# A change to a kernel

A Trainium2 kernel in Tile for eight cores. Each change is traced through the code before it is run; then its result is given, and at the end why.

## The inputs

From the reference program:

~~~python
D_MODEL = 2048
BATCH = 1
SEQ = 256
DEPTH = 1
MIX_WIDTH = D_MODEL
ATTN_WIDTH = MIX_WIDTH // 2
N_ATTN_HEADS = 8
HEAD_DIM = ATTN_WIDTH // N_ATTN_HEADS
ROT_DIM = HEAD_DIM // 4
ROPE_THETA = 500000.0
MOBA_BLOCK = 256
MOBA_TOPK = 3
Q_CHUNK = 32
REC_WIDTH = MIX_WIDTH - ATTN_WIDTH
N_REC_BLOCKS = 16
REC_BLOCK_DIM = REC_WIDTH // N_REC_BLOCKS
CONV_WIDTH = 4
RGLRU_C = 8.0
IN_COLS = 3 * ATTN_WIDTH + 2 * REC_WIDTH
D_FF = ((8 * D_MODEL // 3 + 127) // 128) * 128
FFN_HALF = 0.5
EPS = 1e-6
kernel_name = "macaron_moba_rglru_hybrid_layer"
_drawn_inputs = setup_float32
def setup_float32(seed: int = 0) -> dict:
    key = jax.random.key(0)
    ks = jax.random.split(key, 32)
    f32 = jnp.float32
    L = DEPTH
    def nrm(k, shape, scale):
        return jax.random.normal(k, shape, f32) * scale
    def gain(k, n):
        return 1.0 + 0.05 * jax.random.normal(k, (L, n), f32)
    a0 = jax.random.uniform(ks[13], (L, REC_WIDTH), f32, 0.9, 0.999)
    return {
        "x": nrm(ks[0], (BATCH, SEQ, D_MODEL), 1.0),
        "ffn1_pre_g": gain(ks[1], D_MODEL),
        "ffn1_w_gate_up": nrm(ks[2], (L, D_MODEL, 2 * D_FF), D_MODEL ** -0.5),
        "ffn1_w_down": nrm(ks[3], (L, D_FF, D_MODEL), D_FF ** -0.5),
        "ffn1_post_g": gain(ks[4], D_MODEL),
        "mix_pre_g": gain(ks[5], D_MODEL),
        "w_in": nrm(ks[6], (L, D_MODEL, IN_COLS), D_MODEL ** -0.5),
        "conv_w": nrm(ks[7], (L, CONV_WIDTH, REC_WIDTH), CONV_WIDTH ** -0.5),
        "conv_b": nrm(ks[8], (L, REC_WIDTH), 0.01),
        "rg_w_a": nrm(ks[9], (L, N_REC_BLOCKS, REC_BLOCK_DIM, REC_BLOCK_DIM), REC_BLOCK_DIM ** -0.5),
        "rg_b_a": nrm(ks[10], (L, REC_WIDTH), 0.01),
        "rg_w_x": nrm(ks[11], (L, N_REC_BLOCKS, REC_BLOCK_DIM, REC_BLOCK_DIM), REC_BLOCK_DIM ** -0.5),
        "rg_b_x": nrm(ks[12], (L, REC_WIDTH), 0.01),
        "rg_lambda": jnp.log(a0) - jnp.log1p(-a0),
        "attn_out_g": gain(ks[14], ATTN_WIDTH),
        "rec_out_g": gain(ks[15], REC_WIDTH),
        "w_out": nrm(ks[16], (L, MIX_WIDTH, D_MODEL), MIX_WIDTH ** -0.5),
        "mix_post_g": gain(ks[17], D_MODEL),
        "ffn2_pre_g": gain(ks[18], D_MODEL),
        "ffn2_w_gate_up": nrm(ks[19], (L, D_MODEL, 2 * D_FF), D_MODEL ** -0.5),
        "ffn2_w_down": nrm(ks[20], (L, D_FF, D_MODEL), D_FF ** -0.5),
        "ffn2_post_g": gain(ks[21], D_MODEL),
    }
def setup_float32(seed=0):
    import zlib
    import numpy as np
    out = dict(_drawn_inputs(seed))
    spreads = {}
    factors = {'conv_b': 3.109, 'rg_b_a': 42.243, 'rg_b_x': 26.089, 'ffn2_post_g': 3.493}
    for name, (base, spread) in spreads.items():
        noise = np.random.default_rng([zlib.crc32(name.encode()), seed]).standard_normal(out[name].shape)
        drawn = base * np.exp(spread * noise) if base else spread * noise
        out[name] = __import__('jax').numpy.asarray(drawn.astype(out[name].dtype))
    for name, factor in factors.items():
        out[name] = (out[name] * factor).astype(out[name].dtype)
    return out
def setup_inputs():
    return {k: jnp.asarray(v).astype(jnp.bfloat16) for k, v in setup_float32(0).items()}
~~~

## The kernel

This version passes the check below.

~~~python
import numpy as np
import ml_dtypes
from contextlib import ExitStack
import concourse.bass as bass
from concourse import mybir
C8 = ("core_a", "core_b", "hbm")
BF = mybir.dt.bfloat16
F32 = mybir.dt.float32
I32 = mybir.dt.int32
ACT = mybir.ActivationFunctionType
ALU = mybir.AluOpType
AX = mybir.AxisListType
ENG = mybir.EngineType
EPS = 1e-6
GROUPS = [list(range(8))]
def input_shard_spec():
    return {
        "ffn1_w_down": (None, C8, None),
        "ffn2_w_down": (None, C8, None),
        "w_out": (None, None, C8),
        "conv_w": (None, None, C8),
        "conv_b": (None, C8),
        "rg_w_a": (None, C8, None, None),
        "rg_b_a": (None, C8),
        "rg_w_x": (None, C8, None, None),
        "rg_b_x": (None, C8),
        "rg_lambda": (None, C8),
        "attn_out_g": (None, C8),
        "rec_out_g": (None, C8),
    }
def _consts():
    cb = np.zeros((128, 576), np.float32)
    cb[:, 0:128] = 1.0 / 2048
    q = np.arange(128)
    cb[:, 128:256] = np.where(q[None, :] > q[:, None], -1e30, 0.0)
    for m in range(16):
        cb[m + 16, 256 + m] = -1.0
        cb[m, 256 + 16 + m] = 1.0
    for p in range(128):
        cb[p, 288 + p % 16] = 1.0
        cb[p, 304 + 8 * (p % 16) + 7] = 1.0
    for c in range(8):
        cb[c, 440 + c:568:8] = 1.0
    cb[:, 570:572] = 1.0 / 1024
    cs = np.zeros((32, 512), np.float32)
    inv = 500000.0 ** (-np.arange(0, 32, 2, dtype=np.float32) / np.float32(32))
    ang = np.arange(256, dtype=np.float32)[None, :] * inv.astype(np.float32)[:, None]
    cs[:, 0:256] = np.concatenate([np.cos(ang), np.cos(ang)], 0)
    cs[:, 256:512] = np.concatenate([np.sin(ang), np.sin(ang)], 0)
    t = np.arange(128) // 8
    ct = ((t[:, None] == t[None, :]) / 2048.0).astype(np.float32)
    return cb.astype(ml_dtypes.bfloat16), cs, ct
def kernel(tc, ins, outs):
    nc = tc.nc
    V, S, T, G, Y = nc.vector, nc.scalar, nc.tensor, nc.gpsimd, nc.sync
    pid = nc.sync.partition_id()
    cb_np, cs_np, ct_np = _consts()
    cb_d = nc.inline_tensor(cb_np, name="cbf16")
    cs_d = nc.inline_tensor(cs_np, name="cossin")
    ct_d = nc.inline_tensor(ct_np, name="ctok")
    with ExitStack() as es:
        es.enter_context(tc.manual_schedule(engines={ENG.PE, ENG.Activation, ENG.DVE, ENG.Pool}))
        wp = es.enter_context(tc.sbuf_pool(name="wts", bufs=1))
        cp = es.enter_context(tc.sbuf_pool(name="cst", bufs=1))
        ap = es.enter_context(tc.sbuf_pool(name="act", bufs=1))
        sp = es.enter_context(tc.sbuf_pool(name="scr", bufs=2))
        pp = es.enter_context(tc.psum_pool(name="ps", bufs=1))
        ep = tc.alloc_tile_pool(name="early", bufs=1)
        def bank(tag, dt=F32):
            return pp.tile([128, 512 if dt == F32 else 1024], dt, tag=tag, bufs=3, name="bk" + tag)
        def sbank(dt=F32):
            return pp.tile([128, 512 if dt == F32 else 1024], dt, tag="s", bufs=2, name="sbk")
        dmas = []
        def wload(out, in_, depth=3):
            d = Y.dma_start(out, in_)
            if len(dmas) >= depth:
                tc.add_manual_dep(
                    d.ins, dmas[-depth].ins.name,
                    mybir.DependencyInfo(mybir.DependencyClass.Sync, mybir.DependencyReason.DATA),
                    reason="few loads in flight",
                )
            dmas.append(d)
            return d
        def lnexp_tables():
            S.add_instruction(mybir.InstLoadActFuncSet(name=nc.get_next_instruction_name(), ins=[], outs=[], act_func_set_id=6))
        vec = lambda n: ins[n].rearrange("o (k p) -> (o k) p", p=128)
        lnexp_tables()
        ident = cp.tile([128, 128], BF, name="ident")
        G.memset(ident[:], 0.0)
        G.affine_select(ident[:], ident[:], pattern=[[-1, 128]], compare_op=ALU.not_equal, fill=1.0, base=0, channel_multiplier=1)
        warm = ep.tile([128, 512], BF, name="warm")
        V.memset(warm[:], 0.0)
        epst = cp.tile([128, 1], F32, name="epst")
        V.memset(epst[:], EPS)
        dumt = cp.tile([128, 1], F32, name="dumt")
        onef = cp.tile([128, 128], F32, name="onef")
        V.memset(onef[:], 1.0)
        def touch(f):
            S.activation(dumt[:], epst[:], f)
        xt = [ep.tile([128, 2048], BF, tag="xt", bufs=2, name="xt") for h in range(2)]
        x0 = ins["x"][0]
        vg = cp.tile([16, 128], BF, name="vg1")
        Y.dma_start(xt[0][:, 0:1024], x0[0:128, 0:1024])
        Y.dma_start(vg[:], vec("ffn1_pre_g"))
        Y.dma_start(xt[0][:, 1024:2048], x0[0:128, 1024:2048])
        GU = {1: [], 2: []}
        def load_gu(n, k):
            W = ins[f"ffn{n}_w_gate_up"][0].rearrange("(k p) (t c) -> p k t c", p=128, t=2)
            wt = wp.tile([128, 1440], BF, tag="wgu", bufs=16, name="wgu")
            w = wt[:, 0:1376].rearrange("p (t c) -> p t c", t=2)
            if n == 1:
                wload(w, W[:, k, :, bass.ds(pid * 688, 688)])
            else:
                for t in range(2):
                    wload(w[:, t], W[:, k, t, bass.ds(pid * 688, 688)], 3)
            GU[n].append(wt)
        def tail_gu(n, k):
            w = GU[n][k]
            (V if n == 1 else G).tensor_copy(w[:, 1376:1440], w[:, 624:688])
        wd = [wp.tile([128, 5, 512], BF, name=f"wd{c}") for c in range(4)]
        wdt = wp.tile([64, 2048], BF, name="wdt")
        V.memset(wdt[0:16, :], 0.0)
        def load_d(n):
            W = ins[f"ffn{n}_w_down"][0]
            wload(wdt[16:64, :], W[640:688, :])
            for c in range(4):
                for j0, j1 in ((0, 3), (3, 5)):
                    wload(wd[c][:, j0:j1], W[128 * j0:128 * j1, 512 * c:512 * c + 512].rearrange("(j p) f -> p j f", p=128))
        xo = ep.tile([32, 2048], BF, name="xo")
        load_gu(1, 0)
        wload(xt[1][:], x0[128:256, :])
        for k in range(1, 16):
            load_gu(1, k)
        load_d(1)
        for h in range(2):
            Y.dma_start(xo[16 * h:16 * h + 16, :], x0[bass.ds(pid * 16 + 128 * h, 16), :])
        win = [wp.tile([128, 16, 128], BF, name=f"win{s}") for s in range(5)]
        WI = ins["w_in"][0].rearrange("(k p) (s c) -> p k s c", p=128, s=5)
        for s in (3, 0, 1, 4, 2):
            for b in range(4):
                wload(win[s][:, 4 * b:4 * b + 4], WI[:, 4 * b:4 * b + 4, s, bass.ds(pid * 128, 128)])
        wout = wp.tile([128, 16, 256], BF, name="wout")
        WO = ins["w_out"][0].rearrange("(k p) c -> p k c", p=128)
        for b in range(4):
            wload(wout[:, 4 * b:4 * b + 4], WO[:, 4 * b:4 * b + 4])
        cb = cp.tile([128, 576], BF, name="cb")
        cs = cp.tile([32, 512], F32, name="cs")
        ct = cp.tile([128, 128], F32, name="ct")
        par = cp.tile([128, 128], BF, name="par")
        G.memset(par[:], 0.0)
        wab = cp.tile([128, 2, 128], BF, name="wab")
        G.memset(wab[:], 0.0)
        for i, n in enumerate(["ffn1_post_g", "mix_pre_g", "mix_post_g", "ffn2_pre_g"]):
            G.dma_start(par[16 * i:16 * i + 16, :], vec(n))
        G.dma_start(par[80:84, :], ins["conv_w"][0])
        for i, n in enumerate(["conv_b", "rg_b_a", "rg_b_x", "rg_lambda", "attn_out_g", "rec_out_g"]):
            G.dma_start(par[84 + i:85 + i, :], ins[n][:, :])
        G.dma_start(cb[:], cb_d[:, :])
        for i, n in enumerate(["rg_w_a", "rg_w_x"]):
            for b in range(2):
                G.dma_start(wab[64 * b:64 * b + 64, i, 64 * b:64 * b + 64], ins[n][0, b])
        G.dma_start(cs[:], cs_d[:, :])
        G.dma_start(ct[:], ct_d[:, :])
        gf8 = cp.tile([8, 256], BF, name="gf8")
        G.dma_start(gf8[:], ins["ffn2_post_g"].rearrange("o (c f) -> (o c) f", c=8))
        ones = cb[:, 0:128]
        mask = cb[:, 128:256]
        rotm = cb[0:32, 256:288]
        sel = cb[:, 288:304]
        spread = lambda c: cb[:, 311 - c:439 - c]
        rep8 = cb[0:8, 440:568]
        onec = cb[:, 570:572]
        def two(shape, dt, name):
            return [ap.tile(shape, dt, name=f"{name}{h}") for h in range(2)]
        recv = [[ap.tile([128, 512], BF, name=f"rv{h}{c}") for c in range(4)] for h in range(2)]
        hAB = [[ap.tile([128, 8, 8, 16], BF, name=f"hAB{h}{i}") for i in range(2)] for h in range(2)]
        hsl = lambda h, k: hAB[h][k // 8][:, :, k % 8, :]
        mg = [two([128, 8, 130], BF, f"mg{i}") for i in range(2)]
        yr = two([128, 256], BF, "yr")
        fin = two([128, 8, 256], BF, "fin")
        shared = [t[:] for hh in recv for t in hh]
        shared += [t[:] for l in (*mg, yr, fin, *hAB) for t in l]
        cc = es.enter_context(tc.collective(replica_groups=GROUPS, shared_outs=shared, sems=40))
        nsem = [0]
        def xfer(out, in_, **kw):
            s = cc.sems[nsem[0]]
            nsem[0] += 1
            inc = cc.remote_dma_broadcast_einops(out, in_, remote_sem=s, **kw)
            cc.wait_inc(s, inc, acquire=[out])
        A2A = "R (S a) f -> S (R a) f"
        def dve_rsqrt(src, shape, tag):
            v, y, p = (sp.tile(shape, F32, tag=tag + x, name="rs" + x) for x in "vyp")
            V.tensor_scalar(v[:], src, EPS, None, ALU.add)
            V.tensor_scalar(y.bitcast(I32)[:], v.bitcast(I32)[:], -0.5, 1597463007.0, ALU.mult, ALU.add)
            V.tensor_tensor(p[:], y[:], y[:], ALU.mult)
            V.tensor_scalar(y[:], y[:], 0.375, None, ALU.mult)
            V.tensor_tensor(p[:], p[:], v[:], ALU.mult)
            V.scalar_tensor_tensor(p[:], p[:], -10.0 / 3.0, p[:], ALU.add, ALU.mult)
            V.scalar_tensor_tensor(y[:], p[:], 5.0, y[:], ALU.add, ALU.mult)
            return y
        def act_rsqrt(src, shape, tag, scale=1.0):
            l = sp.tile(shape, F32, tag=tag, name="lnt")
            S.activation(l[:], src, ACT.Ln, scale=scale, bias=epst[:])
            S.activation(l[:], l[:], ACT.Exp, scale=-0.5)
            return l
        wps = bank("g")
        for _ in range(7):
            T.matmul(wps[:], warm[:, 0:128], warm[:], start=True, stop=True)
        hT = [ep.tile([128, 16, 128], BF, name=f"hT1_{h}") for h in range(2)]
        g1 = cp.tile([128, 16], F32, name="g1")
        def x_in(h, q):
            tp = sbank(BF)
            for k in range(4):
                kk = 4 * q + k
                T.transpose(tp[:, 128 * k:128 * k + 128], xt[h][:, 128 * kk:128 * kk + 128], ident[:])
            V.tensor_tensor(
                hT[h][:, 4 * q:4 * q + 4, :], tp[:, 0:512].rearrange("p (k t) -> p k t", k=4),
                g1[:, 4 * q:4 * q + 4].unsqueeze(2).broadcast_to([128, 4, 128]), ALU.mult)
        vps = sbank(BF)
        T.transpose(vps[:, 0:16], vg[:], ident[0:16, 0:16])
        V.tensor_copy(g1[:], vps[:, 0:16])
        for q in range(4):
            x_in(0, q)
        def gu_mm(n, hs, k, banks):
            tails = GU[n]
            w, hsrc = tails[k][:, 0:1376].rearrange("p (t c) -> p t c", t=2), hs(k)
            st, en = k == 0, k == 15
            b0, b1, b2 = banks
            plan = []
            for t in range(2):
                for j in range(4):
                    o = 256 * t + 128 * (j % 2)
                    plan.append(((b0, b1)[j // 2][:, o:o + 128], w[:, t, 128 * j:128 * j + 128], t == 0 and j % 2 == 0))
            plan.append((b2[:, 0:128], w[:, 0, 512:640], True))
            plan.append((b2[:, 128:256], w[:, 1, 512:640], False))
            items = [(0.067, lambda o=o, lw=lw, f=f: T.matmul(o, lw, hsrc, start=st and f, stop=en, skip_group_check=True))
                     for o, lw, f in plan]
            for kk in ((k - 1,) if 0 < k < 15 else (14, 15) if k else ()):
                items.append((0.067, lambda kk=kk: T.matmul(b2[:, 256:384], tails[kk][:, 1312:1440], hs(kk), start=False, stop=en,
                                                            skip_group_check=True)))
            return items
        def ffn_evict(h, banks, rbc, tanh=False):
            b0, b1, b2 = banks
            hid = ap.tile([128, 6, 128], BF, tag=f"hid{h}", name="hid")
            def glu(g, u, out, parts, cols, mid=None):
                if rbc is not None:
                    gs = sp.tile([128, 256], F32, tag="gs", bufs=3, name="gs")
                    gs = gs[0:parts, 0:cols]
                    if cols == 256:
                        V.tensor_tensor(gs.rearrange("p (j t) -> p j t", j=2), g.rearrange("p (j t) -> p j t", j=2),
                                        rbc[0:parts].unsqueeze(1).broadcast_to([parts, 2, 128]), ALU.mult)
                    else:
                        V.tensor_tensor(gs, g, rbc[0:parts], ALU.mult)
                    g = gs
                if mid is None:
                    th = sp.tile([128, 256], F32, tag="th", bufs=3, name="th")
                    mid = th[0:parts, 0:cols]
                if tanh:
                    S.activation(mid, g, ACT.Tanh, scale=0.5)
                    yield
                    V.scalar_tensor_tensor(mid, mid, 1.0, g, ALU.add, ALU.mult)
                else:
                    S.activation(mid, g, ACT.Silu)
                    yield
                V.tensor_tensor(out, mid, u, ALU.mult)
                yield
            gl = [glu(bk[:, 0:256], bk[:, 256:512], hid[:, 2 * bi:2 * bi + 2, :].rearrange("p j t -> p (j t)"), 128, 256)
                  for bi, bk in ((0, b0), (1, b1))]
            gl.append(glu(b2[:, 0:128], b2[:, 128:256], hid[:, 4, :], 128, 128))
            gl.append(glu(b2[64:128, 256:384], b2[0:64, 256:384], hid[0:64, 5, :], 64, 128))
            next(gl[0])
            for i in range(4):
                if i < 3:
                    next(gl[i + 1])
                next(gl[i])
            return hid
        def down_items(h, hid, c, scale, tag="g"):
            st = {}
            sc = scale if scale is not None else 1.0
            two = c == 3
            cuts = ((0, 256), (256, 512)) if two else ((0, 512),)
            def mm(j):
                if j == 0:
                    st["bk"] = [bank(tag) for _ in cuts]
                for (c0, c1), bk in zip(cuts, st["bk"]):
                    w = wd[c][:, j, c0:c1] if j < 5 else wdt[:, 512 * c + c0:512 * c + c1]
                    hh = hid()[:, j, :] if j < 5 else hid()[0:64, 5, :]
                    T.matmul(bk[:, 0:c1 - c0], hh, w, start=j == 0, stop=j == 5)
            def evict():
                part = sp.tile([128, 512], BF, tag="part", bufs=4, name="part")
                bk = st["bk"]
                act = c % 2 == 1
                if not act or two:
                    V.tensor_scalar(part[:, 0:cuts[0][1]], bk[0][:, 0:cuts[0][1]], sc, None, ALU.mult)
                if act or two:
                    c0 = 256 if two else 0
                    S.activation(part[:, c0:512], bk[-1][:, 0:512 - c0], ACT.Copy, scale=sc)
                xfer(recv[h][c][:], part[:], rearrange=A2A)
            return [(0.28, lambda j=j: mm(j)) for j in range(6)] + [(0, evict)]
        def run(items):
            for _, f in items:
                f()
        queue, held = [], []
        def fill(us):
            while queue and us > 0:
                if queue[0][1] in held:
                    break
                c, f = queue.pop(0)
                f()
                us -= c
        def spin(us):
            bk = sbank()
            for _ in range(int(us / 0.06)):
                T.matmul(bk[:, 0:128], ident[:], ident[:], start=True, stop=True)
        bck = lambda t: t[:].unsqueeze(1).broadcast_to([128, 16, 16])
        bca = lambda col: col.unsqueeze(2).broadcast_to([128, 16, 16])
        def stats(sq, dve):
            ps = sbank()
            for k in range(16):
                T.matmul(ps[:, 0:16], ones, sq[:, 16 * k:16 * k + 16], start=k == 0, stop=k == 15)
            return dve_rsqrt(ps[:, 0:16], [128, 16], "st") if dve else act_rsqrt(ps[:, 0:16], [128, 16], "lnn")
        def norm_chain(fps, fview, gview, oview, gpre, xres, xnew, hout, dve=False):
            sq = sp.tile([128, 256], BF, tag="sq", bufs=3, name="sq")
            S.activation(sq[:], fps, ACT.Square)
            fg = sp.tile([128, 16, 16], F32, tag="fg", name="fg")
            V.tensor_tensor(oview(fg), fview, gview, ALU.mult)
            yield
            r = stats(sq, dve)
            V.tensor_tensor(fg[:], fg[:], bck(r), ALU.mult)
            V.tensor_tensor(xnew[:], fg[:], xres[:], ALU.add)
            sq2 = sp.tile([128, 256], BF, tag="sq", bufs=3, name="sq")
            S.activation(sq2[:], xnew[:].rearrange("p k a -> p (k a)"), ACT.Square)
            hg = sp.tile([128, 16, 16], F32, tag="hg", bufs=2, name="hg")
            V.tensor_tensor(hg[:], xnew[:], bca(gpre), ALU.mult)
            yield
            r2 = stats(sq2, dve)
            hm = sp.tile([128, 16, 16], BF, tag="hm", name="hm")
            for i in range(2):
                V.tensor_tensor(hm[:, 8 * i:8 * i + 8], hg[:, 8 * i:8 * i + 8], r2[:].unsqueeze(1).broadcast_to([128, 8, 16]), ALU.mult)
                xfer(hout[i][:], hm[:, 8 * i:8 * i + 8], repeat="R p k a -> S p R k a")
            yield
        def ffn1_norm(h):
            ps = sbank()
            for k in range(16):
                T.matmul(ps[:, 16 * k:16 * k + 16], recv[h][k // 4][:, 128 * (k % 4):128 * (k % 4) + 128], sel,
                         start=True, stop=True)
            yield from norm_chain(ps[:, 0:256], ps[:, 0:256].rearrange("p (k a) -> p k a", k=16), bca(gpost1[:]),
                                  lambda t: t[:], gmixpre, xres_[h], x1[h], hAB[h])
        def mix_norm(h):
            jr = lambda v: v.rearrange("p (r j) a -> p j r a", j=2)
            ps = sbank()
            for j in range(2):
                T.matmul(ps[:, 128 * j:128 * j + 128], yr[h][:, 128 * j:128 * j + 128], ident[:], start=True, stop=True)
            yield from norm_chain(ps[:, 0:256], ps[:, 0:256].rearrange("p (j r a) -> p j r a", j=2, r=8), jr(bca(gmixpost)),
                                  lambda t: jr(t[:]), g2pre, x1[h], x2[h], hAB[h], h == 1)
        rtok, rbc = [], []
        def x_stats(h):
            ssq = sp.tile([128, 2], F32, tag="ssq", name="ssq")
            for i in range(2):
                xs = xt[h][:, 1024 * i:1024 * i + 1024]
                if h == 1 and i == 1:
                    jv = ep.tile([128, 1024], F32, name="jv")
                    V.scalar_tensor_tensor(jv[:], xs, 1.0, xs, ALU.mult, ALU.mult, accum_out=ssq[:, i:i + 1])
                else:
                    junk = ep.tile([128, 1024], BF, tag="junk", name="junk")
                    S.activation(junk[:], xs, ACT.Square, accum_out=ssq[:, i:i + 1])
            l = sp.tile([128, 1], F32, tag="ssl", name="ssl")
            S.activation(l[:], ssq[:, 0:1], ACT.Identity, bias=ssq[:, 1:2])
            r = cp.tile([128, 1], F32, name=f"rtok{h}")
            S.activation(r[:], l[:], ACT.Ln, scale=1.0 / 2048, bias=epst[:])
            S.activation(r[:], r[:], ACT.Exp, scale=-0.5)
            if h == 1:
                for i in range(4):
                    xs = xt[1][:, 512 * i:512 * i + 512]
                    if i % 2 == 0:
                        V.tensor_scalar(xs, xs, r[:], None, ALU.mult)
                    else:
                        S.activation(xs, xs, ACT.Copy, scale=r[:])
                return
            dg = sp.tile([128, 128], F32, tag="dg", bufs=1, name="dg")
            S.activation(dg[:], ident[:], ACT.Copy, scale=r[:])
            rtok.append(r)
            yield
            ps = sbank()
            T.matmul(ps[:, 0:128], onef[:], dg[:], start=True, stop=True)
            rb = cp.tile([128, 128], F32, name=f"rbc{h}")
            V.tensor_copy(rb[:], ps[:, 0:128])
            rbc.append(rb)
            yield
        prm = cp.tile([128, 128], F32, name="prm")
        gpost1 = cp.tile([128, 16], F32, name="gpost1")
        spm = cp.tile([128, 4], F32, name="spm")
        m4 = cp.tile([128, 1], F32, name="m4")
        bh = cp.tile([128, 2], F32, name="bh")
        cdg = cp.tile([128, 4, 128], BF, name="cdg")
        gfin = cp.tile([128, 256], F32, name="gfin")
        xres_ = [cp.tile([128, 16, 16], F32, name=f"xres{h}") for h in range(2)]
        gmixpre, gmixpost, g2pre = prm[:, 16:32], prm[:, 32:48], prm[:, 48:64]
        cbias, gat, grc = prm[:, 84:85], prm[:, 88:89], prm[:, 89:90]
        def params():
            pps = sbank(BF)
            T.transpose(pps[:, 0:128], par[:], ident[:])
            V.tensor_copy(prm[:], pps[:, 0:128])
            lam = prm[:, 87:88]
            V.tensor_scalar(spm[:, 0:1], lam, -1.0, None, ALU.mult)
            V.tensor_tensor(spm[:, 1:2], spm[:, 0:1], lam, ALU.min)
            S.activation(spm[:, 1:2], spm[:, 1:2], ACT.Exp)
            S.activation(spm[:, 2:3], spm[:, 1:2], ACT.Ln, bias=1.0)
            touch(ACT.Silu)
            V.tensor_scalar(spm[:, 0:1], spm[:, 0:1], 0.0, None, ALU.max)
            V.tensor_scalar(gpost1[:], prm[:, 0:16], 0.5, None, ALU.mult)
            V.tensor_scalar(bh[:], prm[:, 85:87], 0.5, None, ALU.mult)
            for j in range(4):
                V.tensor_scalar(cdg[:, j, :], ident[:], prm[:, 80 + j:81 + j], None, ALU.mult)
            V.tensor_tensor(spm[:, 0:1], spm[:, 0:1], spm[:, 2:3], ALU.add)
            V.tensor_scalar(m4[:], spm[:, 0:1], -4.0, None, ALU.mult)
        gub = [[bank(t) for _ in range(3)] for t in "gb"]
        hid = [None, None]
        x1 = [cp.tile([128, 16, 16], F32, name=f"x1_{h}") for h in range(2)]
        x2 = [cp.tile([128, 16, 16], F32, name=f"x2_{h}") for h in range(2)]
        def own_x():
            xps = sbank(BF)
            for k in range(16):
                T.transpose(xps[:, 32 * k:32 * k + 32], xo[:, 128 * k:128 * k + 128], ident[0:32, 0:32])
            for h in range(2):
                V.tensor_copy(xres_[h][:], xps[:, 0:512].rearrange("p (k a) -> p k a", k=16)[:, :, 16 * h:16 * h + 16])
        xs0 = x_stats(0)
        next(xs0)
        for k in range(16):
            if k == 1:
                for _ in x_stats(1):
                    pass
            tail_gu(1, k)
            run(gu_mm(1, lambda k: hT[0][:, k, :], k, gub[0]))
            if k == 3:
                next(xs0)
            if 2 <= k < 6:
                x_in(1, k - 2)
            if k == 9:
                params()
            if k == 11:
                gps = sbank()
                T.matmul(gps[:, 0:256], rep8, gf8[:], start=True, stop=True)
                V.tensor_scalar(gfin[:], gps[:, 0:256], 0.5, None, ALU.mult)
            queue += gu_mm(1, lambda k: hT[1][:, k, :], k, gub[1])
            if 4 <= k < 15:
                fill(0.33 if k < 9 else 0.25)
            if k == 0:
                spin(0.9)
        hid[0] = ffn_evict(0, gub[0], rbc[0][:])
        def glu1():
            hid[1] = ffn_evict(1, gub[1], None, True)
        lnexp_tables()
        fill(1.0)
        for c in range(4):
            run(down_items(0, lambda: hid[0], c, rtok[0][:]))
            if c < 3:
                fill(0.1)
        queue.append((0, glu1))
        held.append(glu1)
        for c in range(4):
            queue += down_items(1, lambda: hid[1], c, 0.5, "b")
        n0 = ffn1_norm(0)
        own_x()
        fill(1.6)
        next(n0)
        fill(0.7)
        next(n0)
        fill(1.9)
        next(n0)
        fill(100)
        touch(ACT.Tanh)
        held.clear()
        fill(0.01)
        spin(1.2)
        for k in range(16):
            load_gu(2, k)
        n1 = ffn1_norm(1)
        xf = {}
        xz = ap.tile([128, 16, 136], BF, name="xz")
        G.memset(xz[:], 0.0)
        def own_pad(h):
            G.tensor_copy(xz[:].rearrange("p k (a c) -> p k a c", c=8)[:, :, 0:16, 7], x2[h][:])
        def own_tok(h):
            ps = sbank()
            for kk in range(2):
                for c in range(8):
                    T.matmul(ps[:, 128 * kk:128 * kk + 128], xz[:, 2 * c + kk, 7 - c:135 - c], ident[:],
                             start=c == 0, stop=c == 7)
            xf[h] = cp.tile([128, 256], F32, name=f"xf{h}")
            S.copy(xf[h][:], ps[:, 0:256])
        ep.release()
        mp = es.enter_context(tc.sbuf_pool(name="mix", bufs=2, reuse_waits="tile"))
        xrb = mp.tile([128, 260], BF, bufs=1, name="xrb")
        V.memset(xrb[:, 0:3], 0.0)
        hrec = mp.tile([128, 256], F32, bufs=1, name="hrec")
        qk, vt = [], []
        v3 = lambda o: o.rearrange("p (r a) -> p r a", r=8)
        def proj(h, s, out):
            for k in range(16):
                T.matmul(v3(out), win[s][:, k, :], hsl(h, k), start=k == 0, stop=k == 15)
        def mixer(h):
            t0 = 128 * h
            nk = 128 * (h + 1)
            sc = 128.0 ** -0.5
            msg = [ap.tile([128, 130], BF, name=f"msg{h}{i}") for i in range(2)]
            mt = lambda shape, dt, tag, bufs=2: mp.tile(shape, dt, tag=tag, bufs=bufs, name=tag)
            xcb, xc = mt([128, 128], BF, "xcb"), mt([128, 128], F32, "xc")
            qkb = mp.tile([128, 2, 128], BF, bufs=1, name=f"qk{h}")
            ro = mt([32, 2, 2, 128], F32, "ro")
            tr = mt([128, 2, 128], F32, "tr")
            tv, av = mt([128, 128], F32, "tv"), mt([128, 128], F32, "av")
            gr, gq = mt([128, 128], F32, "gr"), mt([128, 128], F32, "gq")
            w2, uv = mt([128, 128], F32, "w2"), mt([128, 128], F32, "uv")
            mx = mt([128, 4], F32, "mx")
            pf, pb, pT = mt([128, 256], F32, "pf"), mt([128, 256], BF, "pb"), mt([128, 256], BF, "pT")
            vT = mt([128, 128], BF, "vT")
            vb = mp.tile([128, 128], BF, bufs=1, name=f"v{h}")
            rc = mt([128, 128], F32, "rc")
            sqr, sqa = mt([128, 128], BF, "sqr"), mt([128, 128], BF, "sqa")
            qk.append(qkb)
            vt.append(vb)
            st = {}
            def p_xr():
                bx = bank("gb"[h])
                proj(h, 3, bx[:, 0:128])
                S.copy(xrb[:, 3 + t0:3 + t0 + 128], bx[:, 0:128])
            def p_q():
                st["qk"] = bank("gb"[h])
                proj(h, 0, st["qk"][:, 0:128])
            def conv():
                bc = bank("gb"[h])
                for j in range(4):
                    T.matmul(bc[:, 0:128], cdg[:, j, :], xrb[:, t0 + j:t0 + j + 128], start=j == 0, stop=j == 3)
                S.activation(xcb[:], bc[:, 0:128], ACT.Identity, bias=cbias)
                V.tensor_scalar(xc[:], bc[:, 0:128], cbias, None, ALU.add)
            def p_k():
                bqk = st["qk"]
                proj(h, 1, bqk[:, 128:256])
                S.copy(qkb[:].rearrange("p s t -> p (s t)"), bqk[:, 0:256])
                cos = cs[:, t0:t0 + 128].unsqueeze(1).broadcast_to([32, 2, 128])
                V.tensor_tensor(ro[:, 0], bqk[0:32, 0:256].rearrange("p (s t) -> p s t", s=2), cos, ALU.mult)
            def gates():
                bgt = bank("gb"[h])
                for i in range(2):
                    T.matmul(bgt[:, 128 * i:128 * i + 128], wab[:, i, :], xcb[:], start=True, stop=True)
                for i in range(2):
                    S.activation(tr[:, i, :], bgt[:, 128 * i:128 * i + 128], ACT.Tanh, scale=0.5, bias=bh[:, i:i + 1])
                S.activation(tv[:], tr[:, 0, :], ACT.Tanh, scale=m4[:], bias=m4[:])
            def decay():
                S.activation(av[:], tr[:, 0, :], ACT.Exp, scale=m4[:], bias=m4[:])
            def rope():
                brt = sbank()
                T.matmul(brt[0:32, 0:256], rotm, qkb[0:32].rearrange("p s t -> p (s t)"), start=True, stop=True)
                sin = cs[:, 256 + t0:256 + t0 + 128].unsqueeze(1).broadcast_to([32, 2, 128])
                V.tensor_tensor(ro[:, 1], brt[0:32, 0:256].rearrange("p (s t) -> p s t", s=2), sin, ALU.mult)
                V.tensor_tensor(qkb[0:32], ro[:, 0], ro[:, 1], ALU.add)
            def p_gr():
                bg = bank("gb"[h])
                proj(h, 4, bg[:, 0:128])
                S.copy(gr[:], bg[:, 0:128])
                G.tensor_tensor(gq[:], gr[:], gr[:], ALU.mult)
                G.tensor_scalar(gq[:], gq[:], 0.044715, 1.0, ALU.mult, ALU.add)
                G.tensor_tensor(gq[:], gq[:], gr[:], ALU.mult)
            def p_v():
                bv = bank("gb"[h])
                proj(h, 2, bv[:, 0:128])
                S.copy(vT[:], bv[:, 0:128])
            def v_tok():
                bvt = sbank(BF)
                T.transpose(bvt[:, 0:128], vT[:], ident[:])
                S.copy(vb[:], bvt[:, 0:128])
            def mult():
                V.scalar_tensor_tensor(w2[:], tv[:], -1.0, tv[:], ALU.add, ALU.mult)
                V.scalar_tensor_tensor(uv[:], tr[:, 1, :], 1.0, xc[:], ALU.add, ALU.mult)
                V.scalar_tensor_tensor(uv[:], tv[:], -0.5 * 0.375 * 2.0 ** 0.5, uv[:], ALU.mult, ALU.mult)
            def root():
                y, p = mt([128, 128], F32, "ry3"), mt([128, 128], F32, "rp3")
                V.tensor_scalar(y.bitcast(I32)[:], w2.bitcast(I32)[:], -0.5, 1597463007.0, ALU.mult, ALU.add)
                V.tensor_tensor(p[:], y[:], y[:], ALU.mult)
                V.tensor_tensor(uv[:], uv[:], y[:], ALU.mult)
                st["p"] = p
            def root2():
                p = st["p"]
                V.tensor_tensor(p[:], p[:], w2[:], ALU.mult)
                V.scalar_tensor_tensor(p[:], p[:], -10.0 / 3.0, p[:], ALU.add, ALU.mult)
                V.scalar_tensor_tensor(uv[:], p[:], 5.0, uv[:], ALU.add, ALU.mult)
            def scores():
                bs = bank("gb"[h])
                if h == 1:
                    T.matmul(bs[:, 0:128], qkb[:, 0, :], qk[0][:, 1, :], start=True, stop=True)
                T.matmul(bs[:, t0:t0 + 128], ident[:], mask, start=True, stop=False)
                T.matmul(bs[:, t0:t0 + 128], qkb[:, 0, :], qkb[:, 1, :], start=False, stop=True)
                V.tensor_reduce(mx[:, 0:1], bs[:, 0:nk], AX.X, ALU.max)
                V.tensor_scalar(mx[:, 1:2], mx[:, 0:1], -sc, None, ALU.mult)
                S.activation(pf[:, 0:nk], bs[:, 0:nk], ACT.Exp, scale=sc, bias=mx[:, 1:2], accum_out=mx[:, 2:3])
            def probs():
                V.reciprocal(mx[:, 3:4], mx[:, 2:3])
                V.tensor_scalar(pb[:, 0:nk], pf[:, 0:nk], mx[:, 3:4], None, ALU.mult)
            def probs_t():
                bt = bank("gb"[h], BF)
                for b in range(h + 1):
                    T.transpose(bt[:, 128 * b:128 * b + 128], pb[:, 128 * b:128 * b + 128], ident[:])
                S.copy(pT[:, 0:nk], bt[:, 0:nk])
            def gelu():
                S.activation(gq[:], gq[:], ACT.Tanh, scale=0.7978845608028654)
            def rec():
                V.tensor_tensor_scan(hrec[:, t0:t0 + 128], av[:], uv[:], 0.0 if h == 0 else hrec[:, t0 - 1:t0],
                                     ALU.mult, ALU.add)
                V.scalar_tensor_tensor(gq[:], gq[:], 1.0, gr[:], ALU.add, ALU.mult)
                V.scalar_tensor_tensor(rc[:], gq[:], 0.5, hrec[:, t0:t0 + 128], ALU.mult, ALU.mult)
                S.activation(sqr[:], rc[:], ACT.Square)
                V.tensor_scalar(msg[1][:, 0:128], rc[:], grc, None, ALU.mult)
            def attend():
                bo = bank("gb"[h])
                for b in range(h + 1):
                    T.matmul(bo[:, 0:128], vt[b][:], pT[:, 128 * b:128 * b + 128], start=b == 0, stop=b == h)
                S.activation(sqa[:], bo[:, 0:128], ACT.Square)
                V.tensor_scalar(msg[0][:, 0:128], bo[:, 0:128], gat, None, ALU.mult)
            def send(i):
                s2 = sbank()
                T.matmul(s2[:, 0:2], (sqa, sqr)[i][:], onec, start=True, stop=True)
                V.tensor_copy(msg[i][:, 128:130], s2[:, 0:2])
                xfer(mg[i][h][:], msg[i][:], repeat="R p f -> S p R f")
            def send_r():
                send(1)
            def send_a():
                send(0)
            return locals()
        def out_proj(h):
            bo = bank("gb"[h])
            tot = mp.tile([128, 2], F32, tag="tot", name="tot")
            for i in (1, 0):
                for r in range(8):
                    T.matmul(bo[:, 256 * i:256 * i + 256], mg[i][h][:, r, 0:128], wout[:, 8 * i + r, :],
                             start=r == 0, stop=r == 7)
                V.tensor_reduce(tot[:, i:i + 1], mg[i][h][:, :, 128:129].rearrange("p r s -> p s r"), AX.X, ALU.add)
            ry = dve_rsqrt(tot[:], [128, 2], "ry") if h else act_rsqrt(tot[:], [128, 2], "lny")
            ya = mp.tile([128, 256], F32, tag="ya", bufs=1, name="ya")
            S.activation(ya[:], bo[:, 0:256], ACT.Copy, scale=ry[:, 0:1])
            yb = mp.tile([128, 256], BF, tag="yb", name="yb")
            V.scalar_tensor_tensor(yb[:], bo[:, 256:512], ry[:, 1:2], ya[:], ALU.mult, ALU.add)
            xfer(yr[h][:], yb[:], rearrange=A2A)
        m0, m1 = mixer(0), mixer(1)
        do = lambda m, names: [m[n]() for n in names.split()]
        do(m0, "p_xr")
        fill(0.6)
        do(m0, "conv p_q gates mult p_k decay root")
        fill(0.6)
        do(m0, "rope root2 p_gr")
        fill(0.7)
        do(m0, "scores p_v gelu probs rec")
        fill(1.1)
        do(m0, "probs_t v_tok send_r attend")
        fill(0.5)
        do(m0, "send_a")
        lnexp_tables()
        fill(100)
        load_d(2)
        out_proj(0)
        n0 = mix_norm(0)
        next(n1)
        spin(0.6)
        next(n1)
        spin(1.1)
        next(n0)
        next(n1)
        spin(0.6)
        next(n0)
        spin(1.1)
        next(n0)
        touch(ACT.Tanh)
        do(m1, "p_xr")
        own_pad(0)
        hid2 = [None, None]
        fp = mp
        def finish(h):
            bf_ = bank("b")
            for c in range(8):
                T.matmul(bf_[:, 0:256], spread(c), recv[h][c // 2][:, 256 * (c % 2):256 * (c % 2) + 256],
                         start=c == 0, stop=c == 7)
            jk = fp.tile([128, 256], BF, tag="jk", name="jk")
            fs = fp.tile([128, 1], F32, tag="fs", name="fs")
            S.activation(jk[:], bf_[:, 0:256], ACT.Square, accum_out=fs[:])
            fg = fp.tile([128, 256], F32, tag="fgf", name="fgf")
            V.tensor_tensor(fg[:], bf_[:, 0:256], gfin[:], ALU.mult)
            yield
            bst = sbank()
            T.matmul(bst[:, 0:1], ct[:], fs[:], start=True, stop=True)
            rf = act_rsqrt(bst[:, 0:1], [128, 1], "lnf")
            ob = fp.tile([128, 256], BF, tag="ob", name="ob")
            V.scalar_tensor_tensor(ob[:], fg[:], rf[:], xf[h][:], ALU.mult, ALU.add)
            xfer(fin[h][:], ob[:], repeat="R p f -> S p R f")
            od = outs[0][0][128 * h:128 * h + 128].rearrange("(r a) (c f) -> (a c) r f", r=8, c=8)
            for i in range(2):
                (nc.sync, nc.scalar)[i if h else 0].dma_start(od[:, 4 * i:4 * i + 4], fin[h][:, 4 * i:4 * i + 4, :])
            yield
        def gate_up2(h):
            bks = [bank("gb"[h]) for _ in range(3)]
            items = []
            for k in range(16):
                if h == 0:
                    items.append((0, lambda k=k: tail_gu(2, k)))
                items += gu_mm(2, lambda k: hsl(h, k), k, bks)
            def glu():
                hid2[h] = ffn_evict(h, bks, None, h == 0)
            items.append((0, glu))
            for c in range(4):
                items += down_items(h, lambda: hid2[h], c, 0.5 if h == 0 else None)
            return items
        do(m1, "conv p_q gates mult p_k decay root")
        queue += gate_up2(0)
        fill(0.6)
        do(m1, "rope root2 p_gr")
        fill(0.7)
        do(m1, "scores p_v gelu probs rec")
        fill(1.3)
        do(m1, "probs_t v_tok send_r")
        fill(0.6)
        do(m1, "attend")
        fill(0.6)
        do(m1, "send_a")
        fill(2.4)
        out_proj(1)
        n1 = mix_norm(1)
        fill(2.4)
        next(n1)
        fill(0.7)
        next(n1)
        fill(2.0)
        next(n1)
        while hid2[0] is None:
            fill(0.01)
        touch(ACT.Silu)
        fill(100)
        own_tok(0)
        own_pad(1)
        f0 = finish(0)
        queue += gate_up2(1)
        while hid2[1] is None:
            fill(0.01)
        lnexp_tables()
        fill(2.0)
        next(f0)
        fill(0.8)
        next(f0)
        own_tok(1)
        fill(100)
        for _ in finish(1):
            pass
~~~

## The check

Each version is built for the chip and then run in the instruction-level simulator with its race detector on. The run must end, and the outputs must be finite and agree with the reference within bounds. A version can fail by a data race, a semaphore race, a deadlock, NaN or inf, wrong values, a read of memory that it has not written, or a refusal by the build. The simulator fills memory that was never written with NaN and refuses most reads of bytes that still belong to an earlier tile. Tile gives a tile its slot at its first write; tiles of one tag take their slots in the order in which the code first writes them, while other ready work may be reordered; a deadlock over slots is found when the kernel is built. The race detector takes semaphore waits and drains, with what follows from them, as order. Queue order serves between TensorE's matmuls and transposes, except in the row-tile case below; on another engine it does not order a compute instruction's write after an earlier compute instruction's read, whatever the distance. It also counts as data races, when nothing orders them, two engines on one PSUM bank and 32-partition quadrant, reads included; two matmuls from different row tiles of one tiling mode into one bank and quadrant; and two Pool instructions in which different Q7 cores both read or both write the same 16 partitions, the cores being counted from each operand's start partition. A wait on an engine's compute instruction covers its earlier compute instructions. Most reads of SBUF or PSUM bytes last written under another tensor's name are refused, padding included.

## Change 1, to the kernel above

~~~diff
--- before.py
+++ after.py
@@ -274,7 +274,7 @@
                     next(gl[i + 1])
                 next(gl[i])
             return hid
-        def down_items(h, hid, c, scale, tag="g"):
+        def down_items(h, hid, c, scale, tag="g", only=None):
             st = {}
             sc = scale if scale is not None else 1.0
             two = c == 3
@@ -289,7 +289,7 @@
             def evict():
                 part = sp.tile([128, 512], BF, tag="part", bufs=4, name="part")
                 bk = st["bk"]
-                act = c % 2 == 1
+                act = c % 2 == 1 if only is None else only
                 if not act or two:
                     V.tensor_scalar(part[:, 0:cuts[0][1]], bk[0][:, 0:cuts[0][1]], sc, None, ALU.mult)
                 if act or two:
@@ -459,7 +459,7 @@
         queue.append((0, glu1))
         held.append(glu1)
         for c in range(4):
-            queue += down_items(1, lambda: hid[1], c, 0.5, "b")
+            queue += down_items(1, lambda: hid[1], c, 0.5, "b", True)
         n0 = ffn1_norm(0)
         own_x()
         fill(1.6)
@@ -471,8 +471,8 @@
         fill(100)
         touch(ACT.Tanh)
         held.clear()
-        fill(0.01)
-        spin(1.2)
+        queue.pop(0)[1]()
+        spin(1.0)
         for k in range(16):
             load_gu(2, k)
         n1 = ffn1_norm(1)
@@ -662,7 +662,7 @@
         next(n1)
         spin(0.6)
         next(n1)
-        spin(1.1)
+        spin(1.6)
         next(n0)
         next(n1)
         spin(0.6)
@@ -675,7 +675,7 @@
         hid2 = [None, None]
         fp = mp
         def finish(h):
-            bf_ = bank("b")
+            bf_ = bank("gb"[h])
             for c in range(8):
                 T.matmul(bf_[:, 0:256], spread(c), recv[h][c // 2][:, 256 * (c % 2):256 * (c % 2) + 256],
                          start=c == 0, stop=c == 7)
@@ -690,10 +690,13 @@
             rf = act_rsqrt(bst[:, 0:1], [128, 1], "lnf")
             ob = fp.tile([128, 256], BF, tag="ob", name="ob")
             V.scalar_tensor_tensor(ob[:], fg[:], rf[:], xf[h][:], ALU.mult, ALU.add)
-            xfer(fin[h][:], ob[:], repeat="R p f -> S p R f")
+            for i in range(2):
+                q = slice(64 * i, 64 * i + 64)
+                xfer(fin[h][q], ob[q], repeat="R p f -> S p R f")
             od = outs[0][0][128 * h:128 * h + 128].rearrange("(r a) (c f) -> (a c) r f", r=8, c=8)
             for i in range(2):
-                (nc.sync, nc.scalar)[i if h else 0].dma_start(od[:, 4 * i:4 * i + 4], fin[h][:, 4 * i:4 * i + 4, :])
+                q = slice(64 * i, 64 * i + 64)
+                (nc.sync, nc.scalar)[i if h else 0].dma_start(od[q], fin[h][q])
             yield
         def gate_up2(h):
             bks = [bank("gb"[h]) for _ in range(3)]
@@ -727,7 +730,8 @@
         next(n1)
         fill(0.7)
         next(n1)
-        fill(2.0)
+        while hid2[0] is None:
+            fill(0.01)
         next(n1)
         while hid2[0] is None:
             fill(0.01)
@@ -735,16 +739,20 @@
         fill(100)
         own_tok(0)
         own_pad(1)
+        queue += gate_up2(1)
+        fill(1.0)
+        lnexp_tables()
         f0 = finish(0)
-        queue += gate_up2(1)
+        fill(0.5)
+        next(f0)
+        fill(0.8)
+        next(f0)
+        touch(ACT.Silu)
+        fill(0.5)
+        own_tok(1)
         while hid2[1] is None:
             fill(0.01)
         lnexp_tables()
-        fill(2.0)
-        next(f0)
-        fill(0.8)
-        next(f0)
-        own_tok(1)
         fill(100)
         for _ in finish(1):
             pass
~~~

### Trace

1. The diff in order.
 - `down_items` gains `only=None`, and `evict` takes `act` from it. This picks the engine that reads the PSUM bank and writes tile `part`.
 - The FFN1 half-1 call passes `"b", True`.
 - `fill(0.01)` becomes `queue.pop(0)[1]()`, and `spin(1.2)` becomes `spin(1.0)`.
 - A `spin(1.1)` becomes `spin(1.6)` (tag `s`).
 - `finish` takes `bank("gb"[h])`, so `finish(0)` moves from tag `b` to tag `g`.
 - The `fin` transfer and the output DMAs are cut by partition halves, which uses extra `cc.sems`.
 - `fill(2.0)` becomes a loop until `hid2[0]` exists, before the last `next(n1)`.
 - The tail is reordered: `finish(0)` and `own_tok(1)` go inside the gate/up matmuls of half 1, with table loads moved.

2. `evict` with `only=True`.
 - For c=0, `two` is false and `act` true, so the DVE branch is skipped. ACT runs with c0=0: `part[:, 0:512]` from `bk[-1][:, 0:512]`, a whole bank.
 - c=1 is as before, and c=2 is like c=0.
 - For c=3, `two` is true: DVE writes 0:256 from the first bank and ACT writes 256:512 from the second, `bk[-1][:, 0:256]`.
 - All 512 columns of `part` are written in every case, and the scale is 0.5. A ScalarE read of PSUM with a bf16 write to SBUF is legal.
 - In c=3 the two engines read different banks. `part` has four slots, unchanged. No gap is left in the columns.

3. Does `queue.pop(0)` take the right item?
 - Half 1 queues 160 main items plus 16 tail items, about 11.8 µs in all.
 - The `fill(100)` before it drains until `queue[0][1] in held`, so the head is `(0, glu1)`. The pop runs `glu1`, which sets `hid[1]`.
 - The earlier `fill(0.01)` also ran `mm(0)` of c=0, because `glu1` costs 0. That matmul now comes at the first `fill(0.6)` after `p_xr`, which reads `hid[1]` already assigned.
 - Its bank tag is `b`, while mixer 0 uses `g`, so no bank order is crossed.
 - The queue no longer holds readers of `xt` or `hT` when `ep.release()` comes; the gate/up items are drained. The pop is sound.

4. `spin(1.6)` runs 26 matmuls into one `sbank` instead of 18. That tile is never read and frees its slot afterwards. Nothing else depends on it.

5. The loop before the last `next(n1)`.
 - `gate_up2(0)` items are on the queue with `held` empty. Each `fill(0.01)` pops at least one item, so the loop reaches `glu` and ends. The last trip also runs `mm(0)` of c=0, since `glu` costs 0.
 - That matmul asks for a `g` bank. The three `g` banks of the gate/up are read by `glu`, already issued to ACT and DVE, so a slot frees.
 - PE then meets `stats(sq2, dve)`. `sq2` was written by ACT in the second `next(n1)`, earlier in every queue. `sq` has three slots and `hg` two, and no later tile of these tags comes between.
 - Does the gate/up of half 0 need what the last `next(n1)` sends? It reads `hsl(0, k)`, that is `hAB[0]`, while that step sends to `hAB[1]`. No cycle.
 - `glu` for h=0 uses Tanh and is issued before `touch(ACT.Silu)`. The following `while` is then empty.

6. Tail order.
 - `fill(100)` drains the down items of half 0, so four transfers into `recv[0]` are issued before `finish(0)`.
 - `gate_up2(1)` takes three `b` banks. `fill(1.0)` issues 15 of its items; at k=0 there are 10, so it stops in k=1. They read `hAB[1]`, whose transfers were issued in the last `next(n1)`, and `GU[2]`, whose tail copies `tail_gu(2, k)` ran with half 0.
 - `finish(0)` in tag `b` would now have wanted a fourth `b` bank during an open accumulation. The new line gives it `g`.
 - Tag `g` before it carries five banks from the half-0 down items, each read by an earlier `evict`. After it come the half-1 down items (default tag `g`), behind its readers `jk` and `fg`. Order of first writes equals code order, and every slot is released by earlier instructions.
 - `finish(1)` takes `b`, after `glu` of half 1 has read those banks.

7. Does `finish(0)` in the middle disturb the open accumulation? Its matmuls with `start=True` clear bits in their own 2 KiB bank only, by the Trainium skill's page on PSUM. The gate/up groups lie in three `b` banks, `bst` and the `own_tok(1)` group in `s` banks. Each tile has a whole bank, so no bit of a `b` bank is cleared.

8. Could PE on all cores block at the spread matmuls? They wait for `recv[0]` from every core. Each core issues those half-0 sends before its own `finish(0)`, and none depends on half 1. The `fin[0]` arrival needs only the `ob` of each core, likewise earlier than half-1 work. The wait graph runs forward.

9. New reads and who writes them.
 - `xf[0]` comes from `own_tok(0)` before `finish(0)`.
 - `own_tok(1)` reads `xz` after `own_pad(1)`, which reads `x2[1]`, produced in the middle step of `n1`. `xf[1]` then exists before `finish(1)`.
 - `gfin` and `ct` are old constants. The names all hold.

10. ACT tables. `lnexp_tables()` precedes the Ln and Exp of `finish(0)`, and only Square and matmul items fall between. `touch(ACT.Silu)` follows the second `next(f0)`, then `glu` of half 1 uses Silu, since `tanh` is `h == 0`. A second `lnexp_tables()` follows before the Copies and `finish(1)`. No function is left to a wrong set by the printed order.

11. Semaphores. Transfers before: 8 for FFN1 down, 4 for FFN1 norm, 4 sends, 2 for `out_proj`, 4 for mix norm, 8 for FFN2 down, 2 for finish, which is 32. The split adds 2, giving 34, under `sems=40`. Each index is used once, so no wait can be met by another transfer.

12. The split shapes.
 - `ob[q]` is [64, 256], and `fin[h][q]` is [64, 8, 256], matching "R p f -> S p R f" with p=64, R=8. Starts are 0 and 64, and together they cover 128 partitions.
 - `od` has (a c) = 16·8 = 128 rows; the a step 2048 is 8 times the c step 256, so they merge. `od[q]` is [64, 8, 256], equal to the source.
 - Before, the halves were in r; now they are in partitions, with the same element map.
 - Each output DMA reads exactly the half named in `acquire=[out]`, and both waits are issued before either DMA. The two halves write disjoint bytes, in `fin` and in the output.
 - How the collective's code treats a partial slice of a shared tensor is not printed. Nothing shown restricts it.

13. Weighing. No bank, slot, semaphore or value fault was found. The riskiest new access is the half-tile remote transfer into `fin`; `q = slice(64 * i, 64 * i + 64)`, used alike for the send, the acquire and the read, closes it. Next is `finish(0)` amid the open `b` groups, closed by `bank("gb"[h])`. The version should pass.

Verdict before the run: it passes the check (chance of passing: 85 in 100).

### Result

The version passed the check.

## Why change 1 passed

A near version deadlocked:

~~~text
concourse.bass_interp.DeadlockException: Deadlock detected!
Tile bkb_2114 (needed by I-2115, InstMatmult from kernel.py::680) is waiting for a slot of tag 'b' of pool 'ps' (bufs=3); all of that tag's slots are held by bkb_2087, bkb_2088, bkb_2089.
If the tiles on a line above must be live at the same time, raise bufs= for their tag or give some of them another tag.
Core 0, ins I-2116, InstMatmult from kernel.py::680 deadlocked waiting for instruction I-2115, InstMatmult from kernel.py::680 to start in instruction I-2116
Core 0, ins I-2117, InstMatmult from kernel.py::680 deadlocked waiting for instruction I-2116, InstMatmult from kernel.py::680 to start in instruction I-2117
[cut]
~~~

From that version to this one:

~~~diff
--- before.py
+++ after.py
@@ -676,5 +676,5 @@
         fp = mp
         def finish(h):
-            bf_ = bank("b")
+            bf_ = bank("gb"[h])
             for c in range(8):
                 T.matmul(bf_[:, 0:256], spread(c), recv[h][c // 2][:, 256 * (c % 2):256 * (c % 2) + 256],
~~~

The easiest place to break is the moved `finish(0)`. Its body starts only at the first `next(f0)`, which used to follow the half-1 `glu`; now it follows `queue += gate_up2(1)`, `fill(1.0)` and `fill(0.5)` and comes before that `glu`. `bks = [bank("gb"[h]) for _ in range(3)]` with h=1 takes all three slots of tag `b`. `fill(1.0)` issues 15 matmul items and `fill(0.5)` 8, and k=0 has 10, so all three banks are written. Their readers are in the half-1 `glu`, behind the remaining items, up to k=15, on the queue.

With `bf_ = bank("b")`, as in the near version, `finish(0)` needs a fourth `b` slot. Its first matmul cannot start, and the half-1 matmuls queued behind it on the tensor engine are what would let `glu` run and free a slot. The message says this: `bkb_2114` waits for a slot of tag 'b', all held by `bkb_2087, bkb_2088, bkb_2089`, and I-2116 waits behind I-2115. Line 680 is the `spread(c)` matmul of `finish`, and the numbers show that the three are the gate/up banks: after 2089 come 15 matmuls, one table load and 8 matmuls, 24 names in all, and then `bkb_2114`. The near version's only differing line is this `bank` call.

`bank("gb"[h])` sends `finish(0)` to tag `g`, whose half-0 down banks all have earlier `evict` readers. `finish(1)` keeps `b`, after `glu` has read those banks. The rule, that a slot is held until its readers finish, comes from the message and the code.

On a chip. No chip run of this version is shown, and a pass in the simulator leaves that open.

The trace in hindsight. The forecast was right, and step 6 decided it: it names the fourth `b` bank and the line that avoids it.

Step 8 is false in part. "likewise earlier than half-1 work" does not hold. `fill(1.0)`, `fill(0.5)` and `fill(0.8)` issue 15, 8 and 12 half-1 gate/up items, 35 in all, before the step that makes `ob`. "none depends on half 1" is also too broad: the half-0 down matmuls follow the `next(n1)` that reads `yr[1]`. The waits still run forward, because those transfers were issued earlier.

Step 12 left the handling of a partial slice of a shared tensor open, as its code is not printed. The run settles it for the simulator only. Its "both waits are issued" is loose: `cc.wait_inc` only declares that the semaphore will gain a count, and each output DMA, as a later read of its half, is what waits for it. Recounts of 15, 10, 26, 176 and 34 hold.

To carry over. When a block that takes a PSUM tile is moved in among matmuls whose accumulation banks are still open, count the live tiles of its tag against `bufs` and check that neither the readers which free a slot nor the matmuls those readers wait for sit behind the new matmul on the same queue.
